# A change to a kernel

A Trainium2 kernel in Tile. Each change is traced through the code before it is run; then its result is given, and at the end why.

## The reference

~~~python
import numpy as np
def setup_inputs():
    B, S, N, D = (16, 4096, 2048, 512)
    return {'x': np.random.randn(B, S, D).astype(np.float32), 'indices': np.sort(np.stack([np.random.choice(S, N, replace=False) for _ in range(B)]), axis=1).astype(np.int64), 'w': np.random.randn(D, D).astype(np.float32)}
def reference(x, indices, w):
    B, S, D = x.shape
    N = indices.shape[1]
    b_idx = np.arange(B)[:, None]
    gathered = x[b_idx, indices, :].copy()
    cs = np.cumsum(gathered, axis=1)
    return np.matmul(cs, w).astype(np.float32)
import numpy as _np_drawn
_drawn = setup_inputs
def setup_inputs():
    _np_drawn.random.seed(137565180)
    return _drawn()
~~~

## The kernel

This version passes the check below.

~~~python
from contextlib import ExitStack
import concourse.bass as bass
import concourse.tile as tile
from concourse import bass_utils, mybir
from concourse._compat import with_exitstack
P = 128
FP32 = mybir.dt.float32
FP16 = mybir.dt.float16
U32 = mybir.dt.uint32
class Lane:
    def __init__(self, eng):
        self.eng = eng
        self.seen = {}
    def need(self, sem, value):
        if value > 0 and self.seen.get(sem.num, 0) < value:
            self.eng.wait_ge(sem, value)
            self.seen[sem.num] = value
@with_exitstack
def kernel_body(
    ctx: ExitStack,
    tc: tile.TileContext,
    x: bass.AP,
    indices: bass.AP,
    w: bass.AP,
    out: bass.AP,
):
    nc = tc.nc
    B, S, D = x.shape
    N = indices.shape[1]
    R = 2
    Q = P // R
    DC = D // P
    NT = N // P
    T = B * NT
    G = T // R
    GB = NT // R
    KI = T // P
    FIRST = 2 * R
    NG = 16
    NH = 4
    NA = 4
    NB = 2
    NC = 4
    NO = 8
    LOOP = 4
    AH = 2
    assert D == 512 and N % (R * P) == 0 and T % P == 0
    x_flat = x.rearrange("b s d -> (b s) d")
    const = ctx.enter_context(tc.tile_pool(name="const", bufs=1))
    ps = ctx.enter_context(tc.tile_pool(name="ps", bufs=1, space=bass.MemoryType.PSUM))
    idx_first = const.tile([P, FIRST, 2], U32)
    idx64 = const.tile([P, KI, 2 * P], U32)
    idxf = const.tile([P, KI, P], FP32)
    idxg = const.tile([P, KI, P], U32)
    w32 = const.tile([P, DC, D], FP32)
    w16 = const.tile([P, DC, D], FP16)
    ut = const.tile([P, R, Q], FP16)
    ident = const.tile([P, P], FP32)
    zeros = const.tile([P, D], FP16)
    spare = const.tile([P, 1], FP16)
    g32 = [const.tile([P, R, D], FP32, name=f"g32_{i}") for i in range(NG // R)]
    g16 = [const.tile([P, R, D], FP16, name=f"g16_{i}") for i in range(NH)]
    cst = [const.tile([P, DC, R, P], FP16, name=f"cst{i}") for i in range(NC)]
    ob = [const.tile([P, R, D], FP32, name=f"ob{i}") for i in range(NO)]
    pa = [ps.tile([P, DC, R, Q], FP32, name=f"pa{i}") for i in range(NA)]
    pb = [ps.tile([P, R, D], FP32, name=f"pb{i}") for i in range(NB)]
    ctx.enter_context(tc.tile_critical(no_gpsimd_drain=True))
    def sem(name):
        return tc.alloc_semaphore(name)
    s_z, s_ut, s_wc, s_if, s_pt, s_prep, s_c0, s_c1 = (
        sem(f"s_{n}") for n in ("z", "ut", "wc", "if", "pt", "prep", "c0", "c1")
    )
    s_first = [sem(f"s_first{k}") for k in range(2)]
    s_w = [sem(f"s_w{c}") for c in range(DC)]
    s_idx = [sem(f"s_idx{k}") for k in range(KI)]
    s_el = [sem(f"s_el{j}") for j in range(R)]
    s_ol = [sem(f"s_ol{j}") for j in range(R)]
    s_g = [sem(f"s_g{i}") for i in range(NG)]
    s_o = [sem(f"s_o{i}") for i in range(NO)]
    s_c = sem("s_c")
    s_a = sem("s_a")
    s_d = sem("s_d")
    s_b = sem("s_b")
    s_e = sem("s_e")
    pool, pe, dve, act, sp = (
        Lane(e) for e in (nc.gpsimd, nc.tensor, nc.vector, nc.scalar, nc.sync)
    )
    def gather(t):
        g, r = divmod(t, R)
        if g >= NG // R:
            pool.need(s_c0, R)
            pool.need(s_c, g - NG // R)
        if t < FIRST:
            pool.need(s_first[g], 16)
            ap = idx_first[:, t, 0:1]
        else:
            pool.need(s_prep, t // P + 1)
            ap = idxg[:, t // P, t % P : t % P + 1]
        nc.gpsimd.indirect_dma_start(
            out=g32[g % (NG // R)][:, r, :],
            out_offset=None,
            in_=x_flat,
            in_offset=bass.IndirectOffsetOnAxis(ap=ap, axis=0),
            element_offset=(t // NT) * S * D,
        ).then_inc(s_g[t % NG], 16)
    def cast(g):
        for t in range(R * g, R * g + R):
            act.need(s_g[t % NG], 16 * (t // NG + 1))
        act.need(s_a, R * (g - NH + 1))
        nc.scalar.copy(out=g16[g % NH][:], in_=g32[g % (NG // R)][:]).then_inc(s_c, 1)
    def cast_tile(t, done):
        g, r = divmod(t, R)
        act.need(s_g[t % NG], 16 * (t // NG + 1))
        act.need(s_a, R * (g - NH + 1))
        nc.scalar.copy(out=g16[g % NH][:, r], in_=g32[g % (NG // R)][:, r]).then_inc(done, 1)
    def sums(t, first=0):
        g, r = divmod(t, R)
        if isinstance(first, int):
            if g in (0, G - 1):
                pe.need(s_c1 if g else s_c0, r + 1)
            else:
                pe.need(s_c, g)
            pe.need(s_ut, 4)
            pe.need(s_d, t - NA + 1)
        elif r == 0:
            nc.tensor.wait_ge(s_c, first + g)
        for c in range(DC):
            mm = nc.tensor.matmul(
                out=pa[t % NA][:, c],
                lhsT=g16[g % NH][:, r, c * P : (c + 1) * P],
                rhs=ut[:],
                start=(c == 0),
                stop=(c == DC - 1),
            )
        mm.then_inc(s_a, 1)
    def carry(t):
        g, r = divmod(t, R)
        dve.need(s_b, R * (g - NC + 1))
        dve.need(s_a, t + 1)
        dst = cst[g % NC][:, :, :, r * Q : (r + 1) * Q]
        if t % NT == 0:
            nc.vector.tensor_copy(out=dst, in_=pa[t % NA][:]).then_inc(s_d, 1)
            return
        e = (r - 1) % R
        last = cst[(t - 1) // R % NC][:, :, R - 1, e * Q + Q - 1 : e * Q + Q]
        dve.need(s_d, t)
        nc.vector.tensor_tensor(
            out=dst,
            in0=pa[t % NA][:],
            in1=last.unsqueeze(2).broadcast_to([P, DC, R, Q]),
            op=mybir.AluOpType.add,
        ).then_inc(s_d, 1)
    def project(g, j, first=0):
        if isinstance(first, int):
            pe.need(s_wc, DC)
            pe.need(s_d, R * (g + 1))
            pe.need(s_e, g - NB + 1)
        elif j == 0:
            nc.tensor.wait_ge(s_d, R * first + R * (g + 1))
            nc.tensor.wait_ge(s_e, first + (g - NB + 1))
        for c in range(DC):
            mm = nc.tensor.matmul(
                out=pb[g % NB][:, j],
                lhsT=cst[g % NC][:, c, j, :],
                rhs=w16[:, c, :],
                start=(c == 0),
                stop=(c == DC - 1),
            )
        mm.then_inc(s_b, 1)
    def drain(g):
        act.need(s_o[g % NO], 16 * (g // NO))
        act.need(s_b, R * (g + 1))
        nc.scalar.copy(out=ob[g % NO][:], in_=pb[g % NB][:]).then_inc(s_e, 1)
    def store(g):
        b, h = divmod(g, GB)
        dst = out[b, h * R * P : (h + 1) * R * P, :].rearrange("(p j) d -> p j d", j=R)
        sp.need(s_e, g + 1)
        nc.sync.dma_start(out=dst, in_=ob[g % NO][:]).then_inc(s_o[g % NO], 16)
    def drain_last(j, lane, copy):
        g = G - 1
        lane.need(s_o[g % NO], 16 * (g // NO))
        lane.need(s_b, R * g + j + 1)
        copy(out=ob[g % NO][:, j], in_=pb[g % NB][:, j]).then_inc(s_el[j], 1)
    def store_last():
        b, h = divmod(G - 1, GB)
        dst = out[b, h * R * P : (h + 1) * R * P, :].rearrange("(p j) d -> p j d", j=R)
        for j in range(R):
            sp.need(s_el[j], 1)
            nc.sync.dma_start(out=dst[:, j], in_=ob[(G - 1) % NO][:, j]).then_inc(s_ol[j], 16)
    with nc.allow_non_contiguous_dma(reason="a few indices, one per partition"):
        for k, eng in enumerate((nc.sync, nc.scalar)):
            t = k * R
            eng.dma_start(
                out=idx_first[:, t : t + R, :],
                in_=indices[0, t * P : (t + R) * P]
                .bitcast(U32)
                .rearrange("(t p w) -> p t w", p=P, w=2),
            ).then_inc(s_first[k], 16)
    idx_rows = indices.bitcast(U32).rearrange("b (t q) -> (b t) q", q=2 * P)
    for k in range(KI):
        nc.sync.dma_start(
            out=idx64[:, k, :], in_=idx_rows[k * P : (k + 1) * P, :]
        ).then_inc(s_idx[k], 16)
    for c in range(DC):
        nc.sync.dma_start(out=w32[:, c, :], in_=w[c * P : (c + 1) * P, :]).then_inc(s_w[c], 16)
    for g in range(G - 1):
        store(g)
    store_last()
    for g in range(G - NO, G - 1):
        sp.need(s_o[g % NO], 16 * (g // NO + 1))
    for j in range(R):
        sp.need(s_ol[j], 16)
    nc.gpsimd.memset(ident[:], 1.0).then_inc(s_ut, 1)
    nc.gpsimd.memset(ut[:], 1.0).then_inc(s_ut, 1)
    pool.need(s_ut, 2)
    nc.gpsimd.affine_select(
        out=ident[:],
        in_=ident[:],
        compare_op=mybir.AluOpType.is_equal,
        fill=0.0,
        base=0,
        pattern=[[-1, P]],
        channel_multiplier=1,
    ).then_inc(s_ut, 1)
    nc.gpsimd.affine_select(
        out=ut[:],
        in_=ut[:],
        compare_op=mybir.AluOpType.is_ge,
        fill=0.0,
        base=0,
        pattern=[[1, R], [R, Q]],
        channel_multiplier=-1,
    ).then_inc(s_ut, 1)
    for t in range(T):
        gather(t)
    nc.gpsimd.drain()
    def busy(n):
        pe.need(s_z, 1)
        for _ in range(n):
            nc.tensor.matmul(
                out=pb[NB - 1][:, R - 1], lhsT=zeros[:, :P], rhs=zeros[:], start=True, stop=True
            )
    nc.vector.memset(zeros[:], 0.0).then_inc(s_z, 1)
    for k in range(KI):
        dve.need(s_idx[k], 16)
        nc.vector.tensor_copy(out=idxf[:, k, :], in_=idx64[:, k, 0::2]).then_inc(s_if, 1)
    busy(9)
    for k in range(KI):
        pe.need(s_ut, 3)
        pe.need(s_if, k + 1)
        nc.tensor.transpose(
            out=pb[k % NB][:, 0, :P], in_=idxf[:, k, :], identity=ident[:]
        ).then_inc(s_pt, 1)
    busy(10)
    for k in range(KI):
        dve.need(s_pt, k + 1)
        nc.vector.tensor_copy(out=idxg[:, k, :], in_=pb[k % NB][:, 0, :P]).then_inc(s_prep, 1)
    for c in range(DC // 2, DC):
        dve.need(s_w[c], 16)
        nc.vector.tensor_copy(out=w16[:, c, :], in_=w32[:, c, :]).then_inc(s_wc, 1)
    for t in range(T):
        carry(t)
    drain_last(0, dve, nc.vector.tensor_copy)
    def step(g, first=0):
        for j in range(R):
            project(g, j, first)
            if not isinstance(first, int) or g + AH < G:
                sums(R * (g + AH) + j, first)
    for t in range(R):
        sums(t)
    pe.need(s_prep, KI)
    for j in range(R):
        project(0, j)
        sums(R + j)
    for t in range(2 * R, R * (AH + 1)):
        sums(t)
    for g in range(1, LOOP):
        step(g)
    with nc.tensor.Fori(LOOP, G - LOOP, LOOP) as first:
        for g in range(LOOP):
            step(g, first)
    for g in range(G - LOOP, G - AH - 1):
        step(g)
    project(G - 3, 0)
    project(G - 3, 1)
    sums(T - 2)
    project(G - 2, 0)
    sums(T - 1)
    project(G - 2, 1)
    project(G - 1, 0)
    project(G - 1, 1)
    act.need(s_z, 1)
    nc.scalar.copy(out=spare[:], in_=zeros[:, :1])
    for c in range(DC // 2):
        act.need(s_w[c], 16)
        nc.scalar.copy(out=w16[:, c, :], in_=w32[:, c, :]).then_inc(s_wc, 1)
    for t in range(R):
        cast_tile(t, s_c0)
    for g in range(1, AH + 1):
        cast(g)
    for g in range(G - 1):
        if g + AH + 1 < G - 1:
            cast(g + AH + 1)
        elif g + AH + 1 == G - 1:
            for t in range(T - R, T):
                cast_tile(t, s_c1)
        drain(g)
    drain_last(1, act, nc.scalar.copy)
_INS = ['x', 'indices', 'w']
_OUTS = [((16, 2048, 512), 'float32')]
def kernel(**inputs):
    import numpy as _np
    import concourse.bacc as _bacc
    import concourse.tile as _tile
    from concourse import mybir as _mybir
    from concourse.bass_utils import run_bass_kernel_spmd as _run
    nc = _bacc.Bacc("TRN2", target_bir_lowering=False, num_devices=1)
    arrays, args = {}, []
    for name in _INS:
        a = _np.ascontiguousarray(inputs[name])
        if a.dtype.kind in "iu":
            a = a.astype(_np.int64)
        arrays[f"in_{name}_dram"] = a
        args.append(nc.dram_tensor(f"in_{name}_dram", a.shape, _mybir.dt.from_np(a.dtype), kind="ExternalInput").ap())
    for i, (shape, dtype) in enumerate(_OUTS):
        dt = _mybir.dt.from_np(_np.dtype(dtype))
        args.append(nc.dram_tensor(f"out_{i}_dram", shape, dt, kind="ExternalOutput").ap())
    with _tile.TileContext(nc) as tc:
        kernel_body(tc, *args)
    r = _run(nc, [arrays], core_ids=[0])
    got = tuple(r.results[0][f"out_{i}_dram"] for i in range(len(_OUTS)))
    return got[0]
~~~

## The check

Each version is built for the chip and then run in the instruction-level simulator with its race detector on. The run must end, and the outputs must be finite and agree with the reference within bounds. A version can fail by a data race, a semaphore race, a deadlock, NaN or inf, wrong values, a read of memory that it has not written, or a refusal by the build. The simulator fills memory that was never written with NaN and refuses most reads of bytes that still belong to an earlier tile. Tile gives a tile its slot at its first write; tiles of one tag take their slots in the order in which the code first writes them, while other ready work may be reordered; a deadlock over slots is found when the kernel is built.

## Change 1, to the kernel above

~~~diff
--- before.py
+++ after.py
@@ -42,7 +42,6 @@
     NB = 2
     NC = 4
     NO = 8
-    LOOP = 4
     AH = 2
     assert D == 512 and N % (R * P) == 0 and T % P == 0
     x_flat = x.rearrange("b s d -> (b s) d")
@@ -106,24 +105,18 @@
     def cast(g):
         for t in range(R * g, R * g + R):
             act.need(s_g[t % NG], 16 * (t // NG + 1))
-        act.need(s_a, R * (g - NH + 1))
         nc.scalar.copy(out=g16[g % NH][:], in_=g32[g % (NG // R)][:]).then_inc(s_c, 1)
     def cast_tile(t, done):
         g, r = divmod(t, R)
         act.need(s_g[t % NG], 16 * (t // NG + 1))
-        act.need(s_a, R * (g - NH + 1))
         nc.scalar.copy(out=g16[g % NH][:, r], in_=g32[g % (NG // R)][:, r]).then_inc(done, 1)
-    def sums(t, first=0):
+    def sums(t):
         g, r = divmod(t, R)
-        if isinstance(first, int):
-            if g in (0, G - 1):
-                pe.need(s_c1 if g else s_c0, r + 1)
-            else:
-                pe.need(s_c, g)
-            pe.need(s_ut, 4)
-            pe.need(s_d, t - NA + 1)
-        elif r == 0:
-            nc.tensor.wait_ge(s_c, first + g)
+        if g in (0, G - 1):
+            pe.need(s_c1 if g else s_c0, r + 1)
+        else:
+            pe.need(s_c, g)
+        pe.need(s_d, t - NA + 1)
         for c in range(DC):
             mm = nc.tensor.matmul(
                 out=pa[t % NA][:, c],
@@ -135,7 +128,6 @@
         mm.then_inc(s_a, 1)
     def carry(t):
         g, r = divmod(t, R)
-        dve.need(s_b, R * (g - NC + 1))
         dve.need(s_a, t + 1)
         dst = cst[g % NC][:, :, :, r * Q : (r + 1) * Q]
         if t % NT == 0:
@@ -150,14 +142,8 @@
             in1=last.unsqueeze(2).broadcast_to([P, DC, R, Q]),
             op=mybir.AluOpType.add,
         ).then_inc(s_d, 1)
-    def project(g, j, first=0):
-        if isinstance(first, int):
-            pe.need(s_wc, DC)
-            pe.need(s_d, R * (g + 1))
-            pe.need(s_e, g - NB + 1)
-        elif j == 0:
-            nc.tensor.wait_ge(s_d, R * first + R * (g + 1))
-            nc.tensor.wait_ge(s_e, first + (g - NB + 1))
+    def project(g, j):
+        pe.need(s_d, min(R * (g + 1) + j, T))
         for c in range(DC):
             mm = nc.tensor.matmul(
                 out=pb[g % NB][:, j],
@@ -166,10 +152,10 @@
                 start=(c == 0),
                 stop=(c == DC - 1),
             )
-        mm.then_inc(s_b, 1)
+        if j == R - 1 or g == G - 1:
+            mm.then_inc(s_b, 1)
     def drain(g):
-        act.need(s_o[g % NO], 16 * (g // NO))
-        act.need(s_b, R * (g + 1))
+        act.need(s_b, g + 1)
         nc.scalar.copy(out=ob[g % NO][:], in_=pb[g % NB][:]).then_inc(s_e, 1)
     def store(g):
         b, h = divmod(g, GB)
@@ -179,7 +165,7 @@
     def drain_last(j, lane, copy):
         g = G - 1
         lane.need(s_o[g % NO], 16 * (g // NO))
-        lane.need(s_b, R * g + j + 1)
+        lane.need(s_b, g + j + 1)
         copy(out=ob[g % NO][:, j], in_=pb[g % NB][:, j]).then_inc(s_el[j], 1)
     def store_last():
         b, h = divmod(G - 1, GB)
@@ -251,7 +237,7 @@
         nc.tensor.transpose(
             out=pb[k % NB][:, 0, :P], in_=idxf[:, k, :], identity=ident[:]
         ).then_inc(s_pt, 1)
-    busy(10)
+    busy(5)
     for k in range(KI):
         dve.need(s_pt, k + 1)
         nc.vector.tensor_copy(out=idxg[:, k, :], in_=pb[k % NB][:, 0, :P]).then_inc(s_prep, 1)
@@ -261,32 +247,27 @@
     for t in range(T):
         carry(t)
     drain_last(0, dve, nc.vector.tensor_copy)
-    def step(g, first=0):
-        for j in range(R):
-            project(g, j, first)
-            if not isinstance(first, int) or g + AH < G:
-                sums(R * (g + AH) + j, first)
+    pe.need(s_ut, 4)
     for t in range(R):
         sums(t)
     pe.need(s_prep, KI)
+    pe.need(s_wc, DC)
     for j in range(R):
         project(0, j)
         sums(R + j)
     for t in range(2 * R, R * (AH + 1)):
         sums(t)
-    for g in range(1, LOOP):
-        step(g)
-    with nc.tensor.Fori(LOOP, G - LOOP, LOOP) as first:
-        for g in range(LOOP):
-            step(g, first)
-    for g in range(G - LOOP, G - AH - 1):
-        step(g)
+    for g in range(1, G - AH - 1):
+        for j in range(R):
+            sums(R * (g + AH) + j)
+            project(g, j)
     project(G - 3, 0)
     project(G - 3, 1)
     sums(T - 2)
     project(G - 2, 0)
     sums(T - 1)
     project(G - 2, 1)
+    pe.need(s_e, G - NB)
     project(G - 1, 0)
     project(G - 1, 1)
     act.need(s_z, 1)
@@ -299,6 +280,7 @@
     for g in range(1, AH + 1):
         cast(g)
     for g in range(G - 1):
+        act.need(s_o[g % NO], 16 * (g // NO))
         if g + AH + 1 < G - 1:
             cast(g + AH + 1)
         elif g + AH + 1 == G - 1:
~~~

### Trace

**Step 1. The hunks.**
- `LOOP` goes away; the PE loop is unrolled.
- `cast` and `cast_tile` lose their wait on `s_a` (WAR on `g16`). `sums` loses its dynamic branch and its own `s_ut` wait, and keeps `s_c`/`s_c0`/`s_c1` and `s_d`.
- `carry` loses its wait on `s_b` (WAR on `cst`).
- `project` loses its waits on `s_wc` and `s_e` (WAR on `pb`). It now waits for `s_d >= min(R*(g+1)+j, T)`, and `s_b` is incremented once per group, twice for the last group.
- `drain` waits for `s_b >= g+1`; its `s_o` wait moves to the top of the ACT loop body. `drain_last` waits for `g+j+1`.
- `busy(10)` becomes `busy(5)`.
- PE gets single `s_ut` and `s_wc` waits, `sums` now precedes `project` in a step, and `pe.need(s_e, G - NB)` stands before `project(G-1, 0)`.

Constants: T = 256, G = 128, NB = 2, NC = NH = NA = 4, AH = 2.

**Step 2. Counts on `s_b`.** Groups 0 to 126 give one increment each, so after group g the value is g+1. `drain(126)` waits for 127. `project(127,0)` makes 128 and `project(127,1)` makes 129; `drain_last` waits for 127+0+1 = 128 and 127+1+1 = 129. The counts agree.

**Step 3. Can the new `s_d` wait hang PE?** `project(0,1)` needs 3, thus `carry(2)`, thus `sums(2)`, which is issued just before it. In a middle trip g = 60, `project(60,1)` needs 123, thus `sums(122)`, issued in trip 59 (59+2 = 61, 2*61 = 122). At the tail, `project(125,1)` needs 253, thus `sums(252)`, issued in trip 124. `project(126,1)` needs 255, thus `sums(254)`, issued earlier. `project(127,1)` needs min(257, 256) = 256. None waits on a later PE instruction.

**Step 4. Is `g16` overwritten before its matmuls end?** `cast(g)` for g >= 4 sits in ACT trip g-3, after `drain(g-4)`, which waited for `s_b >= g-3`. That increment is on `project(g-4,1)`, behind both `sums` of group g-4 in PE order. The Trainium skill's TensorE page states that MATMULs start and complete in program order, so those reads are over. For the first, `cast(4)` follows `drain(0)`, and `project(0,1)` is behind `sums(0)` and `sums(1)`. For the last, the `cast_tile` calls of group 127 follow `drain(123)`. The removed wait was implied.

**Step 5. Is `cst` overwritten before `project` reads it?** `carry(2g)` waits for `s_a >= 2g+1`, so `sums(2g)` is complete. It is issued in trip g-2, behind `project(g-3,1)` and therefore behind `project(g-4)`. `carry(8)` needs `sums(8)`, in trip 2, after `project(0)`. At the end, `sums(254)` follows `project(125,1)`, while the slot belonged to group 123. This closes by PE order too.

**Step 6. Does `project` read a finished `cst`?** Both halves of group g are written once `s_d >= 2g+2`, and `project(g,0)` waits for that. `w16` is covered by `pe.need(s_wc, DC)` before the first project, and `ut` by `pe.need(s_ut, 4)` before the first `sums`.

**Step 7. `pa` reuse.** `sums(t)` still waits for `s_d >= t-3`, which is `carry(t-4)`. Outside the old dynamic loop this wait did not change.

**Step 8. `ob` reuse.** The `s_o` wait is now ahead of the cast in the same trip, hence ahead of `drain(g)`. It asks for `store(g-8)`, which depends on an earlier drain only. There is no cycle, and the last group keeps its wait in `drain_last`.

**Step 9. `pb` reuse in the steady state.** `project(g,0)` overwrites `pb[g % 2]`, last read by `drain(g-2)`. Without `s_e`, what tells PE that this drain is over? In a loop trip, `sums(R * (g + AH) + j)` comes first and waits for `s_c >= g+2`, the cast of group g+2. ACT issues that cast in trip g-1, behind `drain(g-2)`; the skill calls the ScalarE queue strict FIFO. For g = 2, `sums(8)` waits for `cast(4)`, which follows `drain(0)`. For g = 60, `sums(124)` waits for `cast(62)`, issued after `drain(58)`. For g = 124, `sums(252)` waits for `s_c >= 126`; `cast(126)` is in trip 123, after `drain(122)`. The cover holds through g = 124. For g = 0 and 1, the earlier readers of `pb` are the index copies, covered by `s_prep >= KI`.

**Step 10. The same question at the tail.** The order is `project(125,0)`, `project(125,1)`, `sums(254)`, `project(126,0)`, `sums(255)`, `project(126,1)`, then `s_e >= 126`.
- `project(125,0)` writes `pb[1]`, read by `drain(123)`. The newest ACT fact PE holds is `s_c >= 126`, and ACT trip 123 issues `cast(126)` before `drain(123)`. Its own wait is `s_d >= 252`, i.e. `carry(251)`, which depends on `sums(251)` and not on `drain(123)`. No chain reaches `drain(123)`.
- `project(126,0)` writes `pb[0]`, read by `drain(124)`. `sums(254)` waits for `s_c1 >= 1`. ACT trip 124 is `cast_tile(254)`, `cast_tile(255)`, `drain(124)`, so both `s_c1` increments precede that drain. `s_d >= 254`, and 255 for j = 1, come from `carry(253)` and `carry(254)`, again without `drain(124)` behind them.

**Step 11. Can timing hide it?** For group 126, as soon as `cast_tile(254)` ends, PE may run four short matmuls of `sums(254)` and begin writing `pb[0][:, 0]`. Meanwhile ACT must still wait for gather 255, copy it, and only then read all of `pb[0]` in `drain(124)`. So the overwrite can readily come before or during the read. `pe.need(s_e, G - NB)` stands after both writers and covers only `project(127)` against `drain(125)`.

**Step 12. The rest.** `busy(5)` writes `pb[1][:, 1]`, which no one reads then; fewer repeats change no data. Operands and shapes are unchanged, so no legality question arises.

**Step 13. Weighing.** The `g16`, `cst` and steady-state `pb` waits were redundant under the new PE order. At the tail the `sums` that carried the `pb` guarantee no longer stands ahead of `project(125)` and is too early for `project(126)`. Two PE writes to PSUM therefore have no ordering against ACT reads of the same banks. Wrong values in groups 123 or 124 could follow, but the race detector should meet the unordered access first. The forecast is a data race on `pb`.

Verdict before the run: it fails with a data race (chance of passing: 5 in 100).

### Result

The version failed with a data race.

~~~text
PsumBankConflict: PSUM bank conflict (core 0): PE WRITE(pb1_100) and the earlier Activation READ(pb1_100) both use PSUM bank 6, partitions 0-31, and nothing orders them: the earlier instruction is Activation instruction #256 and engine PE is only synchronized with Activation instructions through #255.
Prior Instruction I-5252 : ACT TensorCopy wait:S[s_b]>=124 out=[dt.float32@ob3_90_set:[[1024, 128], [1, 1024]]] in=[dt.float32@pb1_100_set:[[1024, 128], [1, 1024]]]  update:S[s_e]++1
Current Instruction I-4462 :  PE Matmult wait:S[s_d]>=252 out=[dt.float32@pb1_100_set:[[1024, 128], [1, 512]]] in=[dt.float16@w16_66_set:[[2048, 128], [1, 512]], dt.float16@cst1_84_set:[[1024, 128], [1, 128]]] start_tensor_calc=True stop_tensor_calc=False tile_size=(128, 128) tile_position=(0, 0) 
~~~

## Trying a fix

Step 10 found this fault: Activation #256, waiting for `s_b` >= 124, is `drain(123)` reading `pb1`; the PE write with `s_d` >= 252 is `project(125, 0)`. PE needs `s_e` >= 124 there and, for the step's second gap, `s_e` >= 125 before `project(126, 0)`.

~~~diff
--- before.py
+++ after.py
@@ -262,7 +262,9 @@
             sums(R * (g + AH) + j)
             project(g, j)
+    pe.need(s_e, G - NB - 2)
     project(G - 3, 0)
     project(G - 3, 1)
     sums(T - 2)
+    pe.need(s_e, G - NB - 1)
     project(G - 2, 0)
     sums(T - 1)
~~~

`drain(g)` raises `s_e` to g+1, so 124 and 125 prove `drain(123)` and `drain(124)` complete. Those drains need `project(123, 1)` and `project(124, 1)`, both issued earlier, and the casts ahead of them need only gathers, so no cycle arises. The existing wait for 126 still covers `project(127, 0)`, and the loop keeps its cover through `s_c`. The remaining risk is another removed wait whose implied order the detector does not accept; the recount found none. Chance of passing: 92 in 100.

The patched version passed the check.

The pass confirms that the two `s_e` waits close the fault; neither was run alone, so the second, before `project(G - 2, 0)`, rests on step 10's argument, and nothing was run on a chip. The patch cures it by putting back two of the removed tail waits, while the loop keeps its form. "the casts ahead of them need only gathers" leaves out the trip's `s_o` wait, which closes no cycle.

## Why change 1 failed

The deciding rule, in the message and the Trainium skill's PSUM page, is that two engines' accesses to one bank and quadrant must be ordered. Before the change `pe.need(s_e, g - NB + 1)` in `project` did that at the tail; the patch restores its thresholds there. By that page a TensorE write colliding with a ScalarE read raises an error and corrupts the read on a chip; an early overwrite would also lose the unread result (not run).

The trace in hindsight. The forecast was right, by the right cause. Step 10 decided it, naming the reported pair. Step 13's "Two PE writes to PSUM" is a false count: four `project` calls are uncovered, (125,0), (125,1), (126,0) and (126,1), each of four matmuls. The second place that step 10 named, `project(126,0)` against `drain(124)`, has its own wait in the patched version. That version's pass fits the closings of steps 4, 5 and 9 on `g16`, `cst` and the loop's `pb`, since it adds no waits there. Step 11's timing is not shown by a run.

To carry over. When a buffer-reuse wait is dropped because another wait implies it, recheck the implication at every use of the buffer, the start and the tail included, where the instruction carrying it may be moved or absent and the other engine may issue the awaited copy before the reader.
